# A change to a kernel

A Trainium2 kernel in Tile. Each change is traced through the code before it is run; then its result is given, and at the end why.

## The inputs

From the reference program:

~~~python
D_MODEL = 1024
BATCH = 1
SEQ = 256
DEPTH = 2
HEAD_DIM = 64
N_A_LAYERS = DEPTH // 2
N_B_LAYERS = DEPTH - N_A_LAYERS
DIFF_HEADS = D_MODEL // (2 * HEAD_DIM)
DIL_GROUPS = ((128, 1), (512, 4), (2048, 16))
N_GROUPS = len(DIL_GROUPS)
DIL_HEADS = D_MODEL // HEAD_DIM
D_FF = 4 * D_MODEL
ROPE_THETA = 10000.0
BLOCK = 128
LAM_STD = 0.1
EPS = 1e-6
kernel_name = 'yoco_diffattn_dilated_hybrid'
_drawn_inputs = setup_inputs
def setup_inputs(seed: int = 0) -> dict:
    key = jax.random.key(seed)
    ks = jax.random.split(key, 21)
    f32 = jnp.float32
    nA, nB, G, D = N_A_LAYERS, N_B_LAYERS, N_GROUPS, HEAD_DIM
    def w(k, shape, fan_in):
        return jax.random.normal(k, shape, f32) * (fan_in ** -0.5)
    def gain(k, shape):
        return 1.0 + 0.02 * jax.random.normal(k, shape, f32)
    return {
        'x': jax.random.normal(ks[0], (BATCH, SEQ, D_MODEL), f32),
        'a_norm': gain(ks[1], (nA, D_MODEL)),
        'a_w_qkv': w(ks[2], (nA, D_MODEL, 3 * D_MODEL), D_MODEL),
        'a_q_gain': gain(ks[3], (nA, D)),
        'a_k_gain': gain(ks[4], (nA, D)),
        'a_lam_q1': LAM_STD * jax.random.normal(ks[5], (nA, D), f32),
        'a_lam_k1': LAM_STD * jax.random.normal(ks[6], (nA, D), f32),
        'a_lam_q2': LAM_STD * jax.random.normal(ks[7], (nA, D), f32),
        'a_lam_k2': LAM_STD * jax.random.normal(ks[8], (nA, D), f32),
        'a_sub_gain': gain(ks[9], (nA, 2 * D)),
        'a_w_o': w(ks[10], (nA, D_MODEL, D_MODEL), D_MODEL),
        'kv_norm': gain(ks[11], (D_MODEL,)),
        'kv_w': w(ks[12], (D_MODEL, 2 * G * DIL_HEADS * D), D_MODEL),
        'kv_k_gain': gain(ks[13], (G, D)),
        'b_norm': gain(ks[14], (nB, D_MODEL)),
        'b_w_q': w(ks[15], (nB, D_MODEL, G * DIL_HEADS * D), D_MODEL),
        'b_q_gain': gain(ks[16], (nB, G, D)),
        'b_w_o': w(ks[17], (nB, DIL_HEADS * D, D_MODEL), DIL_HEADS * D),
        'm_norm': gain(ks[18], (DEPTH, D_MODEL)),
        'm_w_up': w(ks[19], (DEPTH, D_MODEL, D_FF), D_MODEL),
        'm_w_down': w(ks[20], (DEPTH, D_FF, D_MODEL), D_FF),
    }
def setup_inputs(seed=0):
    import zlib
    import numpy as np
    out = dict(_drawn_inputs(seed))
    spreads = {}
    factors = {'a_q_gain': 3.164,
     'a_k_gain': 4.032,
     'a_lam_q1': 8.0,
     'a_sub_gain': 3.535,
     'kv_norm': 8.0,
     'kv_k_gain': 8.0,
     'b_norm': 8.0,
     'b_q_gain': 8.0,
     'm_norm': 2.679}
    for name, (base, spread) in spreads.items():
        noise = np.random.default_rng([zlib.crc32(name.encode()), seed]).standard_normal(out[name].shape)
        drawn = base * np.exp(spread * noise) if base else spread * noise
        out[name] = __import__('jax').numpy.asarray(drawn.astype(out[name].dtype))
    for name, factor in factors.items():
        out[name] = (out[name] * factor).astype(out[name].dtype)
    return out
~~~

## The kernel

This version passes the check below. Parts that the changes do not touch are left out, as marked.

~~~python
import math
from contextlib import ExitStack
import numpy as np
import concourse.bass as bass
import concourse.tile as tile
from concourse import mybir
from concourse._compat import with_exitstack
F32 = mybir.dt.float32
F32R = mybir.dt.float32r
AF = mybir.ActivationFunctionType
ALU = mybir.AluOpType
AX = mybir.AxisListType
P = 128
S = 256
NT = S // P
DM = 1024
KT = DM // P
HD = 64
NH = DM // HD
HP = NH // 2
G = 3
DILATION = (1, 4, 16)
SPAN = 128
DFF = 4 * DM
FC = 256
NFC = DFF // FC
EPS = 1e-6
# ... lines 28 to 39 stand in the diff
        self.dma = 0
    def fetch(self):
        while self.dma < len(self.chunks) and self.dma < self.half // 2 + self.bufs:
            src, n = self.chunks[self.dma]
            t = self.pool.tile([P, WSLOT], F32, name="raw", tag="raw")
            if self.dma == 0:
                for i in range(2):
                    sl = slice(i * (n // 2), (i + 1) * (n // 2))
                    self.nc.sync.dma_start(t[:, sl], src[:, sl])
            else:
                self.nc.sync.dma_start(t[:, :n], src)
            self.raw[self.dma] = t
# ... lines 52 to 61 stand in the diff
        self.nc.scalar.activation(hi[:, :n], raw, AF.Copy)
        self.nc.vector.tensor_tensor(lo[:, :n], raw, hi[:, :n].bitcast(F32), op=ALU.subtract)
        self.half += 1
        self.fetch()
        return True
    def get(self, c, i):
        while self.half <= 2 * c + i:
            assert self.split_half()
        return self.parts[c, i]
    def release(self, c, i):
        self.done = 2 * c + i + 1
    def pump(self):
        for _ in range(2):
            if self.half < self.done + AHEAD:
                self.split_half()
@with_exitstack
def trunk(ctx, tc, a):
    nc = tc.nc
    const = ctx.enter_context(tc.tile_pool(name="const", bufs=1))
    wpool = ctx.enter_context(tc.tile_pool(name="wpool", bufs=3))
    hpool = ctx.enter_context(tc.tile_pool(name="hpool", bufs=1))
    small = ctx.enter_context(tc.tile_pool(name="small", bufs=6))
    wk = ctx.enter_context(tc.tile_pool(name="wk", bufs=2))
# ... lines 85 to 87 left out
    def wps():
        return banks.tile([P, 512], F32, name="wps", tag="bank")
    chunks, at = [], {}
    def plan(key, src, n):
        at[key] = len(chunks)
        chunks.append((src, n))
    def plan_mlp(layer):
        for j in range(NFC + 1):
            if j < NFC:
                plan(("up", layer, j), a["wup"][layer, j], KT * FC)
            if j > 0:
                plan(("dn", layer, j - 1), a["wdn"][layer, j - 1], 2 * DM)
    for hd in range(KT):
        for i in range(2):
            plan(("A", hd, i), a["wA"][hd, i], 4 * 384)
    for i in range(4):
        plan(("oA", i), a["woA"][i], 2 * DM)
    plan_mlp(0)
    for hp in range(HP):
        for i in range(3):
            for j in range(2):
                plan(("B", hp, i, j), a["wB"][hp, i, j], 4 * 384)
# ... lines 110 to 150 stand in the diff
        lprod = wk.tile([P, 2, HD], F32, name="lprod", tag="T")
        nc.vector.tensor_tensor(lprod, lamv[:, :, 0, :], lamv[:, :, 1, :], op=ALU.mult)
        ls = const.tile([P, 4], F32, name="ls")
        nc.vector.reduce_sum(ls[:, 0:2], lprod, axis=AX.X)
        le = const.tile([P, 2], F32, name="le")
        nc.scalar.activation(le, ls[:, 0:2], AF.Exp)
        nc.vector.tensor_tensor(ls[:, 2:3], le[:, 1:2], le[:, 0:1], op=ALU.subtract)
        nc.vector.tensor_scalar(nlam, ls[:, 2:3], -LAM_INIT, None, op0=ALU.add)
        nc.vector.tensor_scalar(sgain, gcol[:, 5 * KT:5 * KT + 1], 1.0 - LAM_INIT, None, op0=ALU.mult)
    active = []
    def tick():
        W.pump()
# ... lines 163 to 168 left out
            except StopIteration:
                active.remove(ent)
    def start(gen):
        ent = [gen, 0]
        active.append(ent)
        return ent
# ... lines 175 to 181 stand in the diff
                                 accum_out=ssx[:, n * NT + t:n * NT + t + 1])
    def rms(ssx, name, square):
        ss = small.tile([P, 8], F32, name="ssum", tag="ssum")
        nc.vector.tensor_tensor(ss[:, :NT], ssx[:, 0:NT], ssx[:, NT:2 * NT], op=ALU.add)
        ms = small.tile([P, 8], F32, name="ms", tag="ms")
        nc.vector.tensor_scalar(ms[:, :NT], ss[:, :NT], 1.0 / DM, EPS, op0=ALU.mult, op1=ALU.add)
        r = const.tile([P, 2 * NT], F32, name=name)
        if square:
            nc.vector.reciprocal(r[:, :NT], ms[:, :NT])
        else:
# ... lines 192 to 198 stand in the diff
            for k in range(2):
                kt = 4 * n + 2 * q + k
                for t in range(NT):
                    nc.tensor.transpose(ps[:, k * S + t * P:k * S + (t + 1) * P],
                                        x[:, t, kt * P:(kt + 1) * P], ident)
            pss.append(ps)
        for gi, hi, lo in outs:
            for q in range(2):
                kts = [(k, 4 * n + 2 * q + k) for k in range(2)]
                for k, kt in kts:
                    g = gcol[:, gi * KT + kt:gi * KT + kt + 1]
                    nc.scalar.activation(hi[:, kt, :], pss[q][:, k * S:(k + 1) * S], AF.Copy, scale=g)
                for k, kt in kts:
                    g = gcol[:, gi * KT + kt:gi * KT + kt + 1]
                    nc.vector.scalar_tensor_tensor(lo[:, kt, :], pss[q][:, k * S:(k + 1) * S], g,
                                                   hi[:, kt, :].bitcast(F32), op0=ALU.mult, op1=ALU.subtract)
    def pair_tiles(tag):
        hi = hpool.tile([P, KT, S], F32R, name=f"{tag}h", tag=f"{tag}h")
        lo = hpool.tile([P, KT, S], F32R, name=f"{tag}l", tag=f"{tag}l")
        return hi, lo
    def gemm_half(pss, h, key, j, i, n):
        hh, hl = h
        wh, wl = W.get(at[(*key, j)], i)
        for t in range(NT):
            tok = slice(t * P, (t + 1) * P)
            ps = pss[t][:, :n]
            for k in range(2):
                kt = 4 * j + 2 * i + k
                c = slice(k * n, (k + 1) * n)
                nc.tensor.matmul(ps, hh[:, kt, tok], wh[:, c], start=kt == 0, stop=False)
                nc.tensor.matmul(ps, hh[:, kt, tok], wl[:, c], start=False, stop=False)
                nc.tensor.matmul(ps, hl[:, kt, tok], wh[:, c], start=False, stop=kt == KT - 1)
        W.release(at[(*key, j)], i)
    def gemm(h, key, n):
        pss = [accum() for _ in range(NT)]
        for j in range(2):
            for i in range(2):
                gemm_half(pss, h, key, j, i, n)
# ... lines 237 to 254 stand in the diff
        nc.vector.tensor_scalar(ms[:, :nsub], ss[:, :nsub], 1.0 / HD, eps, op0=ALU.mult, op1=ALU.add)
        u = T[:, 0]
        t1 = T[:, 1, :n]
        swapped = bass.AP(tensor=t1.tensor, offset=t1.offset + HD // 2,
                          ap=[t1.ap[0], [HD, nsub], [-(HD // 2), 2], [1, HD // 2]])
        nc.gpsimd.tensor_tensor(
            u[:, :n].rearrange("p (h a d) -> p h a d", a=2, d=HD // 2),
            T[:, 0, :n].rearrange("p (h a d) -> p h a d", a=2, d=HD // 2), swapped, op=ALU.add)
        f = small.tile([P, 8], F32, name="f", tag="f")
        nc.gpsimd.tensor_tensor(f[:, :nsub], ms[:, :nsub], half[:, :nsub], op=ALU.pow)
        qn = wk.tile([P, 384], F32, name="qn", tag="qn", bufs=6)
        nc.gpsimd.tensor_tensor(
            qn[:, :n].rearrange("p (h d) -> p h d", d=HD), u[:, :n].rearrange("p (h d) -> p h d", d=HD),
            f[:, :nsub, None].to_broadcast([P, nsub, HD]), op=ALU.mult)
        return qn
    def split(out_hi, out_lo, ps):
        nc.scalar.activation(out_hi, ps, AF.Copy)
        nc.vector.tensor_tensor(out_lo, ps, out_hi.bitcast(F32), op=ALU.subtract)
    def scores(ps, qh, ql, kh, kl, rows, qs, ks):
# ... lines 274 to 307 stand in the diff
            add(t, 0)
# ... lines 309 to 321 stand in the diff
            self.key, self.oh, self.ol = key, oh, ol
            self.acc = [[accum() for _ in range(2)] for _ in range(NT)]
        def mm(self, kt, t, n):
            wh, wl = W.get(at[(self.key, kt // 2)], kt % 2)
            tok = slice(t * P, (t + 1) * P)
            c = slice(n * 512, (n + 1) * 512)
            ps = self.acc[t][n]
            nc.tensor.matmul(ps, self.oh[:, kt, tok], wh[:, c], start=kt == 0, stop=False)
            nc.tensor.matmul(ps, self.oh[:, kt, tok], wl[:, c], start=False, stop=False)
            nc.tensor.matmul(ps, self.ol[:, kt, tok], wh[:, c], start=False, stop=kt == KT - 1)
        def body(self, kt):
            for t in range(NT):
# ... lines 334 to 336 left out
            W.release(at[(self.key, kt // 2)], kt % 2)
        def group(self, t, n):
            for kt in (6, 7):
                self.mm(kt, t, n)
            if t == 1 and n == 1:
                W.release(at[(self.key, 3)], 1)
# ... lines 343 to 345 left out
    class Mlp:
        def __init__(self, layer, h):
            self.layer, self.h = layer, h
            self.ps = [None, None]
        def up_mm(self, j, f, kts):
            wh, wl = W.get(at[("up", self.layer, j)], f)
            o = self.ps[f]
            for kt in kts:
                c = slice(kt * P, (kt + 1) * P)
                nc.tensor.matmul(o, wh[:, c], self.h[0][:, kt, :], start=kt == 0, stop=False)
# ... lines 356 to 368 stand in the diff
            if i == 0:
                self.ps = [wps()[:, :S], wps()[:, :S]]
            for f in range(2):
                self.up_mm(0, f, range(4 * i, 4 * i + 4))
                tick()
            if i == 1:
                W.release(at[("up", self.layer, 0)], 1)
                self.u = self.relu2([(self.ps[f], slice(f * S, (f + 1) * S)) for f in range(2)])
        def up(self, j):
            ps = wps()
            self.ps = [ps[:, f * S:(f + 1) * S] for f in range(2)]
            for f in range(2):
                self.up_mm(j, f, range(KT))
                W.release(at[("up", self.layer, j)], f)
                if f == 0:
                    tick()
            u = self.relu2([(ps, slice(0, 512))])
            tick()
            return u
        def down_mm(self, j, u, f, t, n):
            dh, dl = W.get(at[("dn", self.layer, j)], f)
            uh, ul = u
            tok = slice(f * S + t * P, f * S + (t + 1) * P)
            c = slice(n * 512, (n + 1) * 512)
            first, last = j == 0 and f == 0, j == NFC - 1 and f == 1
# ... lines 394 to 397 left out
        def run(self, rr):
            self.rr = rr
            u = self.u
            self.acc = [[accum() for _ in range(2)] for _ in range(NT)]
            for j in range(1, NFC):
# ... lines 403 to 406 left out
                for f in range(2):
                    for t in range(NT):
                        for n in range(2):
                            self.down_mm(j - 1, u, f, t, n)
                    W.release(at[("dn", self.layer, j - 1)], f)
                    tick()
                u = nu
        def group(self, t, n):
            for i in range(2):
                for f in range(2):
                    self.down_mm(NFC - 2 + i, self.tail[i], f, t, n)
            if t == 1 and n == 1:
                W.release(at[("dn", self.layer, NFC - 1)], 1)
# ... lines 420 to 463 stand in the diff
        oss = small.tile([P, 2], F32, name="oss", tag="oss")
        for q in range(2):
            nc.scalar.activation(oc[:, q, :], orow[:, q, :], AF.Square, accum_out=oss[:, q:q + 1])
        ms = small.tile([P, 8], F32, name="ms", tag="ms")
        nc.vector.scalar_tensor_tensor(ms[:, :2], oss, 1.0 / P, cf[:, :, 1], op0=ALU.mult, op1=ALU.add)
        ors = small.tile([P, 2], F32, name="ors", tag="ors")
        nc.gpsimd.tensor_tensor(ors, ms[:, :2], half[:, :2], op=ALU.pow)
        for q in range(2):
            nc.scalar.activation(orow[:, q, :], orow[:, q, :], AF.Copy, scale=ors[:, q:q + 1])
# ... lines 473 to 536 stand in the diff
    gens = []
    for hd in range(KT):
        vt = wk.tile([P, NT, 2, P], F32R, name="v", tag="v", bufs=3)
        qns = []
# ... lines 541 to 547 stand in the diff
        tick()
# ... lines 549 to 555 stand in the diff
        op.body(kt)
    for kt in (6, 7):
        finish(gens[kt])
    h = pair_tiles("hT")
# ... lines 560 to 565 stand in the diff
    ssx = small.tile([P, 4], F32, name="ssx", tag="ssx")
    acc0 = []
    def first_B(i):
        if i == 0:
            acc0.extend([accum(), accum()])
        for j in range(2):
# ... lines 572 to 574 left out
    boundary(mlp.group, mlp.add, [(3, *hq), (2, *hk)], ssx, first_B)
    rb = rms(ssx, "rB", False)
    oh, ol = pair_tiles("oT")
    gens = []
    for hp in range(HP):
        rows = [[None] * NT, [None] * NT]
        vts = []
        for i, hx in ((0, hq), (1, hk), (2, hk)):
            pss = acc0 if hp == 0 and i == 0 else gemm(hx, ("B", hp, i), 384)
# ... lines 584 to 590 stand in the diff
                    nc.scalar.activation(vt[:, :, 0, :], psv, AF.Copy, scale=rb[t])
                    nc.vector.scalar_tensor_tensor(vt[:, :, 1, :], psv, rb[t], vt[:, :, 0, :].bitcast(F32),
# ... lines 593 to 599 stand in the diff
        op.body(kt)
    for kt in (6, 7):
        finish(gens[kt])
    h = pair_tiles("hT")
    ssx = small.tile([P, 4], F32, name="ssx", tag="ssx")
    mlp = Mlp(1, h)
    boundary(op.group, op.add, [(4, *h)], ssx, mlp.first)
    mlp.run(rms(ssx, "rM1", True))
    out = a["out"].rearrange("(t p) d -> p t d", p=P)
    for t in range(NT):
        for n in range(2):
            mlp.group(t, n)
            mlp.add(t, n)
            nc.sync.dma_start(out[:, t, n * 512:(n + 1) * 512], x[:, t, n * 512:(n + 1) * 512])
def _consts():
    f32 = np.float32
    inv = f32(1.0) / (f32(10000.0) ** (np.arange(0, HD, 2, dtype=f32) / f32(HD)))
# ... lines 617 to 631 stand in the diff
        [col(i["a_norm"][0]), col(i["m_norm"][0]), col(i["kv_norm"]), col(i["b_norm"][0]), col(i["m_norm"][1]),
         np.asarray(i["a_sub_gain"][0])[:, None]], axis=1)
    a["ghead"] = np.concatenate(
        [np.asarray(i["a_q_gain"]), np.asarray(i["a_k_gain"]), np.asarray(i["b_q_gain"])[0],
         np.asarray(i["kv_k_gain"])], axis=0)
    a["lamv"] = np.stack([np.stack([i["a_lam_q1"][0], i["a_lam_k1"][0]]),
                          np.stack([i["a_lam_q2"][0], i["a_lam_k2"][0]])])
    w = np.asarray(i["a_w_qkv"])[0].reshape(2, 4, P, 3, KT, P)
    a["wA"] = w.transpose(4, 0, 2, 1, 3, 5).reshape(KT, 2, P, 4 * 384)
    def kt2(w):
        return np.asarray(w).reshape(4, 2, P, DM).transpose(0, 2, 1, 3).reshape(4, P, 2 * DM)
# ... lines 643 to 650 stand in the diff
    a["wup"] = up.transpose(0, 3, 2, 4, 1, 5).reshape(2, NFC, P, KT * FC)
    dn = np.asarray(i["m_w_down"]).reshape(2, NFC, 2, P, DM)
    a["wdn"] = dn.transpose(0, 1, 3, 2, 4).reshape(2, NFC, P, 2 * DM)
    return {k: np.ascontiguousarray(v) for k, v in a.items()}
def kernel(**inputs):
# ... lines 656 to 658 left out
    nc = bacc.Bacc("TRN2", target_bir_lowering=False, num_devices=1)
    aps = {n: nc.dram_tensor(f"in_{n}", v.shape, mybir.dt.from_np(v.dtype), kind="ExternalInput").ap()
           for n, v in arrays.items()}
    aps["out"] = nc.dram_tensor("out_x", (S, DM), F32, kind="ExternalOutput").ap()
    with tile.TileContext(nc) as tc:
# ... lines 664 to 667 stand in the diff
~~~

## The check

Each version is built for the chip and then run in the instruction-level simulator with its race detector on. The run must end, and the outputs must be finite and agree with the reference within bounds. A version can fail by a data race, a semaphore race, a deadlock, NaN or inf, wrong values, a read of memory that it has not written, or a refusal by the build. The simulator fills memory that was never written with NaN and refuses most reads of bytes that still belong to an earlier tile. Tile gives a tile its slot at its first write; tiles of one tag take their slots in the order in which the code first writes them, while other ready work may be reordered; a deadlock over slots is found when the kernel is built.

## Change 1, to the kernel above

~~~diff
--- before.py
+++ after.py
@@ -28,12 +28,14 @@
 NEG = -1.0e30
 LAM_INIT = 0.8 - 0.6 * math.exp(-0.3 * 0)
 WSLOT = 2048
-AHEAD = 5
+ORDER = np.arange(S).reshape(HD, 2, 2).transpose(1, 0, 2).reshape(S)
+AHEAD = 4
+SUB = ((2, 0, 1), (3, 4, 5))
 YA = (2, 2, 3, 2, 3)
 YB = (2, 2, 2, 2, 3, 3)
 class Weights:
-    def __init__(self, nc, pool, chunks, bufs):
-        self.nc, self.pool, self.chunks, self.bufs = nc, pool, chunks, bufs
+    def __init__(self, nc, pool, chunks, bufs, halves):
+        self.nc, self.pool, self.chunks, self.bufs, self.halves = nc, pool, chunks, bufs, halves
         self.raw, self.parts = {}, {}
         self.half = 0
         self.done = 0
@@ -52,10 +54,10 @@
             self.dma += 1
     def split_half(self):
         c, i = divmod(self.half, 2)
-        if c >= len(self.chunks) or self.half >= self.done + 2 * self.bufs:
+        if c >= len(self.chunks) or self.half >= self.done + self.halves:
             return False
-        hi = self.pool.tile([P, WSLOT // 2], F32R, name="whi", tag="whi", bufs=2 * self.bufs)
-        lo = self.pool.tile([P, WSLOT // 2], F32R, name="wlo", tag="wlo", bufs=2 * self.bufs)
+        hi = self.pool.tile([P, WSLOT // 2], F32R, name="whi", tag="whi", bufs=self.halves)
+        lo = self.pool.tile([P, WSLOT // 2], F32R, name="wlo", tag="wlo", bufs=self.halves)
         self.parts[c, i] = hi, lo
         n = self.chunks[c][1] // 2
         raw = self.raw[c][:, i * n:(i + 1) * n]
@@ -110,41 +112,44 @@
     for i in range(4):
         plan(("oB", i), a["woB"][i], 2 * DM)
     plan_mlp(1)
-    W = Weights(nc, wpool, chunks, 3)
-    x = const.tile([P, NT, DM], F32, name="x")
+    W = Weights(nc, wpool, chunks, 3, 5)
+    x0 = hpool.tile([P, NT, DM], F32, name="x0", tag="hKh")
     xin = a["x"].rearrange("(t p) d -> p t d", p=P)
     ident = const.tile([P, P], F32, name="ident")
     nc.sync.dma_start(ident, a["ident"])
     gcol = const.tile([P, 5 * KT + 1], F32, name="gcol")
-    nc.sync.dma_start(x[:, :, 0:512], xin[:, :, 0:512])
+    nc.sync.dma_start(x0[:, :, 0:512], xin[:, :, 0:512])
     nc.sync.dma_start(gcol, a["gcol"])
-    nc.sync.dma_start(x[:, :, 512:], xin[:, :, 512:])
+    nc.sync.dma_start(x0[:, :, 512:], xin[:, :, 512:])
     W.fetch()
-    gr = wk.tile([P, 12, HD], F32, name="gr", tag="sm1")
+    x = const.tile([P, NT, DM], F32, name="x")
+    gr = wk.tile([P, 16, HD], F32, name="gr", tag="sm")
     ghead = gr[:, 0:8, :]
     nc.gpsimd.dma_start(ghead, a["ghead"][None, :, :].to_broadcast([P, 8, HD]))
-    rope = gr[:, 8:12, :].rearrange("p (t c) d -> p t c d", t=NT)
+    rope = gr[:, 8:16, :].rearrange("p (o t c) d -> p o t c d", o=2, t=NT)
     nc.gpsimd.dma_start(rope, a["rope"])
     lamv = wk.tile([P, 2, 2, HD], F32, name="lamv", tag="T")
     nc.gpsimd.dma_start(lamv, a["lamv"][None, :, :, :].to_broadcast([P, 2, 2, HD]))
-    mask = const.tile([P, 11 * P], F32, name="mask")
-    nc.gpsimd.dma_start(mask, a["mask"])
+    mask = const.tile([P, 10, P], F32, name="mask")
+    nc.gpsimd.dma_start(mask, a["mask"].rearrange("p (b k) -> p b k", k=P))
+    nc.gpsimd.dma_start(x, a["xp"].rearrange("(t p) d -> p t d", p=P))
     half = const.tile([P, 8], F32, name="half")
     nc.gpsimd.memset(half, -0.5)
-    tabA = const.tile([P, NT, 2, 4, HD], F32, name="tabA")
-    tabB = const.tile([P, 2, NT, 2, G, HD], F32, name="tabB")
+    tabA = hpool.tile([P, NT, 2, 4, HD], F32, name="tabA", tag="tabA")
+    tabB = const.tile([P, 2, NT, 2, 5, HD], F32, name="tabB")
     def tables_A():
         for t in range(NT):
             for i in range(2):
                 nc.gpsimd.tensor_tensor(
-                    tabA[:, t, :, 2 * i:2 * i + 2, :], rope[:, t, :, None, :].to_broadcast([P, 2, 2, HD]),
+                    tabA[:, t, :, 2 * i:2 * i + 2, :], rope[:, 0, t, :, None, :].to_broadcast([P, 2, 2, HD]),
                     ghead[:, None, i:i + 1, :].to_broadcast([P, 2, 2, HD]), op=ALU.mult)
     def tables_B():
         for t in range(NT):
             for i in range(2):
-                nc.gpsimd.tensor_tensor(
-                    tabB[:, i, t], rope[:, t, :, None, :].to_broadcast([P, 2, G, HD]),
-                    ghead[:, None, 2 + G * i:2 + G * (i + 1), :].to_broadcast([P, 2, G, HD]), op=ALU.mult)
+                for e, g, n in ((0, 1, 2), (2, 0, 3)):
+                    nc.gpsimd.tensor_tensor(
+                        tabB[:, i, t, :, e:e + n, :], rope[:, 1, t, :, None, :].to_broadcast([P, 2, n, HD]),
+                        ghead[:, None, 2 + G * i + g:2 + G * i + g + n, :].to_broadcast([P, 2, n, HD]), op=ALU.mult)
     nlam = const.tile([P, 1], F32, name="nlam")
     sgain = const.tile([P, 1], F32, name="sgain")
     def lambda_():
@@ -175,7 +180,7 @@
     def finish(ent):
         while ent in active:
             tick()
-    def square_sums(ssx, n):
+    def square_sums(ssx, x, n):
         for t in range(NT):
             junk = wk.tile([P, 768], F32, name="junk", tag="T")
             nc.scalar.activation(junk[:, :512], x[:, t, n * 512:(n + 1) * 512], AF.Square,
@@ -192,7 +197,7 @@
             nc.gpsimd.tensor_tensor(r[:, :NT], ms[:, :NT], half[:, :NT], op=ALU.pow)
             nc.vector.tensor_scalar(r[:, NT:], ms[:, :NT], EPS, None, op0=ALU.mult)
         return [r[:, t:t + 1] for t in range(2 * NT)]
-    def make_hT(n, outs):
+    def make_hT(x, n, outs):
         pss = []
         for q in range(2):
             ps = wps()
@@ -237,18 +242,16 @@
                 if not (j == 1 and i == 1):
                     tick()
         return pss
+    def windows(tab):
+        return bass.AP(tensor=tab.tensor, offset=tab.offset, ap=[tab.ap[0], [2 * HD, 2], [1, 3 * HD]])
     def qk_rows(ps, nsub, eps, tabs):
         n = nsub * HD
         sq = wk.tile([P, 384], F32, name="sq", tag="sq")
         nc.scalar.activation(sq[:, :n], ps[:, :n], AF.Square)
         T = wk.tile([P, 2, 384], F32, name="T", tag="T")
         for cs in range(2):
-            tab, rep = tabs[cs]
-            d = [P, nsub // rep, rep, HD]
-            nc.vector.tensor_tensor(
-                T[:, cs, :n].rearrange("p (g h d) -> p g h d", h=rep, d=HD),
-                ps[:, :n].rearrange("p (g h d) -> p g h d", h=rep, d=HD),
-                tab[:, :, None, :].to_broadcast(d), op=ALU.mult)
+            nc.vector.tensor_tensor(T[:, cs, :n].rearrange("p (h d) -> p h d", h=2),
+                                    ps[:, :n].rearrange("p (h d) -> p h d", h=2), tabs[cs], op=ALU.mult)
         ss = small.tile([P, 8], F32, name="ss", tag="ss")
         nc.vector.reduce_sum(ss[:, :nsub], sq[:, :n].rearrange("p (h d) -> p h d", d=HD), axis=AX.X)
         ms = small.tile([P, 8], F32, name="ms", tag="ms")
@@ -274,34 +277,11 @@
         nc.tensor.matmul(ps, qh[rows, qs], kh[rows, ks], start=True, stop=False)
         nc.tensor.matmul(ps, qh[rows, qs], kl[rows, ks], start=False, stop=False)
         nc.tensor.matmul(ps, ql[rows, qs], kh[rows, ks], start=False, stop=True)
-    Q0, Q1 = slice(0, P), slice(P, S)
-    K0 = slice(S, S + P)
+    def block(b):
+        return slice(b * P, (b + 1) * P)
     KALL = slice(S, 2 * S)
     def masked(out, ps, m, init, mx):
         nc.vector.tensor_tensor_reduce(out, ps, m, 1.0, init, ALU.add, ALU.max, mx)
-    def softmax_exp(sm, mx, den):
-        nm = small.tile([P, 1], F32, name="nm", tag="nm")
-        nc.vector.tensor_scalar(nm, mx, -(HD ** -0.5), None, op0=ALU.mult)
-        nc.scalar.activation(sm, sm, AF.Exp, bias=nm, scale=HD ** -0.5, accum_out=den)
-    def transposed_pair(qns, g):
-        tp = wps()
-        for i, (tiles, c) in enumerate(qns):
-            for t in range(NT):
-                nc.tensor.transpose(tp[:, i * S + t * P:i * S + (t + 1) * P],
-                                    tiles[t][:, c + g * P:c + (g + 1) * P], ident)
-        th = wk.tile([P, 512], F32R, name="th", tag="th", bufs=3)
-        tl = wk.tile([P, 512], F32R, name="tl", tag="tl", bufs=3)
-        split(th, tl, tp)
-        return th, tl
-    def transposed_probs(q0, q1):
-        pp = wps()
-        nc.tensor.transpose(pp[:, 0:P], q0, ident)
-        nc.tensor.transpose(pp[:, P:2 * P], q1[:, 0:P], ident)
-        nc.tensor.transpose(pp[:, 2 * P:3 * P], q1[:, P:2 * P], ident)
-        ph = wk.tile([P, 384], F32R, name="ph", tag="ph", bufs=3)
-        pl = wk.tile([P, 384], F32R, name="pl", tag="pl", bufs=3)
-        split(ph, pl, pp[:, :384])
-        return ph, pl
     def boundary(group, add, outs, ssx, first):
         for t in range(NT):
             group(t, 0)
@@ -309,13 +289,13 @@
             tick()
         group(0, 1)
         add(0, 1)
-        make_hT(0, outs)
-        square_sums(ssx, 0)
+        make_hT(x, 0, outs)
+        square_sums(ssx, x, 0)
         group(1, 1)
         add(1, 1)
         first(0)
-        make_hT(1, outs)
-        square_sums(ssx, 1)
+        make_hT(x, 1, outs)
+        square_sums(ssx, x, 1)
         first(1)
     class OutProj:
         def __init__(self, key, oh, ol):
@@ -356,13 +336,13 @@
                 nc.tensor.matmul(o, wh[:, c], self.h[1][:, kt, :], start=False, stop=False)
                 nc.tensor.matmul(o, wl[:, c], self.h[0][:, kt, :], start=False, stop=kt == KT - 1)
         def relu2(self, srcs):
-            rl = wk.tile([P, 512], F32, name="rl", tag="sm1")
+            rl = wk.tile([P, 512], F32, name="rl", tag="sm")
             for src, sl in srcs:
                 nc.scalar.activation(rl[:, sl], src, AF.Relu)
             sq = wk.tile([P, 512], F32, name="usq", tag="T")
             nc.vector.tensor_tensor(sq, rl, rl, op=ALU.mult)
-            uh = wk.tile([P, 512], F32R, name="uh", tag="th", bufs=3)
-            ul = wk.tile([P, 512], F32R, name="ul", tag="tl", bufs=3)
+            uh = wk.tile([P, 512], F32R, name="uh", tag="ph")
+            ul = wk.tile([P, 512], F32R, name="ul", tag="pl")
             split(uh, ul, sq)
             return uh, ul
         def first(self, i):
@@ -420,44 +400,57 @@
         def add(self, t, n):
             xs = x[:, t, n * 512:(n + 1) * 512]
             nc.vector.scalar_tensor_tensor(xs, self.acc[t][n], self.rr[t], xs, op0=ALU.mult, op1=ALU.add)
-    def attn_A(hd, qns, vt, oh, ol):
+    def attn_A(hd, qr, kr, vt, oh, ol):
         yield YA[0]
-        th, tl = transposed_pair([(qns, 0), (qns, P)], 0)
+        tp = wps()
+        for i, (tiles, c) in enumerate(((qr, 0), (kr, P))):
+            for t in range(NT):
+                nc.tensor.transpose(tp[:, i * S + t * P:i * S + (t + 1) * P], tiles[t][:, c:c + P], ident)
+        th = wk.tile([P, 512], F32R, name="th", tag="th")
+        tl = wk.tile([P, 512], F32R, name="tl", tag="tl")
+        split(th, tl, tp)
         yield YA[1]
         mx = small.tile([P, 4], F32, name="mx", tag="mx")
         den = small.tile([P, 2, 2], F32, name="den", tag="den")
-        sm1 = wk.tile([P, 2, 2 * P], F32, name="sm1", tag="sm1")
-        sm0 = wk.tile([P, 2, P], F32, name="sm0", tag="sm0")
+        sm = wk.tile([P, 2, 3 * P], F32, name="smA", tag="sm")
         for c in range(2):
             rows = slice(c * HD, (c + 1) * HD)
             sc = wps()
-            scores(sc[:, 0:S], th, tl, th, tl, rows, Q1, KALL)
-            scores(sc[:, S:S + P], th, tl, th, tl, rows, Q0, K0)
-            masked(sm1[:, c, :], sc[:, 0:S], mask[:, 9 * P:11 * P], -3e38, mx[:, c:c + 1])
-            masked(sm0[:, c, :], sc[:, S:S + P], mask[:, 6 * P:7 * P], -3e38, mx[:, 2 + c:3 + c])
+            scores(sc[:, 0:S], th, tl, th, tl, rows, block(1), KALL)
+            scores(sc[:, S:S + P], th, tl, th, tl, rows, block(0), slice(S, S + P))
+            masked(sm[:, c, 0:S], sc[:, 0:S], mask[:, 8:10, :].rearrange("p b k -> p (b k)"),
+                   -3e38, mx[:, 2 + c:3 + c])
+            masked(sm[:, c, S:S + P], sc[:, S:S + P], mask[:, 9, :], -3e38, mx[:, c:c + 1])
+        nm = small.tile([P, 4], F32, name="nm", tag="nm")
+        nc.vector.tensor_scalar(nm, mx, -(HD ** -0.5), None, op0=ALU.mult)
         for c in range(2):
-            softmax_exp(sm1[:, c, :], mx[:, c:c + 1], den[:, 1, c:c + 1])
-            softmax_exp(sm0[:, c, :], mx[:, 2 + c:3 + c], den[:, 0, c:c + 1])
+            for q, cols in ((1, slice(0, S)), (0, slice(S, S + P))):
+                nc.scalar.activation(sm[:, c, cols], sm[:, c, cols], AF.Exp, bias=nm[:, 2 * q + c:2 * q + c + 1],
+                                     scale=HD ** -0.5, accum_out=den[:, q, c:c + 1])
         cf = small.tile([P, 2, 2], F32, name="cf", tag="cf")
         nc.vector.reciprocal(cf[:, :, 0], den[:, :, 1])
-        nc.vector.tensor_tensor(cf[:, :, 0], cf[:, :, 0], den[:, :, 0], op=ALU.mult)
-        nc.vector.tensor_scalar(cf[:, :, 0], cf[:, :, 0], nlam, None, op0=ALU.mult)
+        nc.vector.scalar_tensor_tensor(cf[:, :, 0], cf[:, :, 0], nlam, den[:, :, 0], op0=ALU.mult, op1=ALU.mult)
         nc.vector.scalar_tensor_tensor(cf[:, :, 1], den[:, :, 0], EPS, den[:, :, 0], op0=ALU.mult, op1=ALU.mult)
-        for i, sm in ((1, sm1), (0, sm0)):
-            nc.vector.scalar_tensor_tensor(sm[:, 0, :], sm[:, 1, :], cf[:, i, 0:1], sm[:, 0, :],
+        for q, cols in ((1, slice(0, S)), (0, slice(S, S + P))):
+            nc.vector.scalar_tensor_tensor(sm[:, 0, cols], sm[:, 1, cols], cf[:, q, 0:1], sm[:, 0, cols],
                                            op0=ALU.mult, op1=ALU.add)
         yield YA[2]
-        ph, pl = transposed_probs(sm0[:, 0, :], sm1[:, 0, :])
+        pp = wps()
+        for i in range(3):
+            nc.tensor.transpose(pp[:, block(i)], sm[:, 0, block(i)], ident)
+        ph = wk.tile([P, 3, P], F32R, name="phA", tag="ph")
+        pl = wk.tile([P, 3, P], F32R, name="plA", tag="pl")
+        split(ph, pl, pp[:, :384].rearrange("p (b q) -> p b q", b=3))
         yield YA[3]
         po = wps()
         for q in range(2):
             o2 = po[:, q * 2 * P:(q + 1) * 2 * P]
             for j in range(q + 1):
-                b = slice((2 * j + q - j) * P, (2 * j + q - j + 1) * P)
+                b = j if q else 2
                 nc.tensor.matmul(o2, ph[:, b], vt[:, j], start=j == 0, stop=False)
                 nc.tensor.matmul(o2, pl[:, b], vt[:, j], start=False, stop=j == q)
         pov = po.rearrange("p (q l d) -> p q l d", q=2, l=2)
-        oc = wk.tile([P, 2, P], F32, name="oc", tag="ot")
+        oc = wk.tile([P, 2, P], F32, name="oc", tag="sq")
         nc.scalar.activation(oc, pov[:, :, 1, :], AF.Copy)
         orow = wk.tile([P, 2, P], F32, name="orow", tag="oT")
         nc.vector.tensor_tensor(orow, pov[:, :, 0, :], oc, op=ALU.add)
@@ -473,64 +466,104 @@
         yield YA[4]
         pt = wps()
         for q in range(2):
-            nc.tensor.transpose(pt[:, q * P:(q + 1) * P], orow[:, q, :], ident)
-        nc.scalar.activation(oh[:, hd, :], pt[:, :S], AF.Copy, scale=sgain)
-        nc.vector.scalar_tensor_tensor(ol[:, hd, :], pt[:, :S], sgain, oh[:, hd, :].bitcast(F32),
-                                       op0=ALU.mult, op1=ALU.subtract)
-    def attn_B(hp, qn, kn, vts, oh, ol):
+            nc.tensor.transpose(pt[:, block(q)], orow[:, q, :], ident)
+        ptv = pt[:, :S].rearrange("p (m h l) -> p h m l", h=2, l=2)
+        for t in range(NT):
+            o = oh[:, hd, block(t)].rearrange("p (m l) -> p m l", l=2)
+            nc.scalar.activation(o, ptv[:, t], AF.Copy, scale=sgain)
+            nc.vector.scalar_tensor_tensor(ol[:, hd, block(t)].rearrange("p (m l) -> p m l", l=2), ptv[:, t], sgain,
+                                           o.bitcast(F32), op0=ALU.mult, op1=ALU.subtract)
+    def attn_B(hp, qr, kr, vts, kd, oh, ol):
+        def both(hh):
+            tp = wps()
+            for i, tiles in enumerate((qr, kr)):
+                for t in range(NT):
+                    c = 4 * hh * HD
+                    nc.tensor.transpose(tp[:, i * S + t * P:i * S + (t + 1) * P], tiles[t][:, c:c + P], ident)
+            q2 = wk.tile([P, 2, S], F32R, name="q2", tag="q2", bufs=1)
+            nc.scalar.activation(q2[:, 0], tp[:, :S], AF.Copy)
+            for g in range(2):
+                rows = slice(g * HD, (g + 1) * HD)
+                nc.scalar.activation(kd[rows, 0, :, g, :], tp[rows, S:].rearrange("p (b k) -> p b k", b=NT), AF.Copy)
+            nc.vector.tensor_tensor(q2[:, 1], tp[:, :S], q2[:, 0].bitcast(F32), op=ALU.subtract)
+            for g in range(2):
+                rows = slice(g * HD, (g + 1) * HD)
+                nc.vector.tensor_tensor(kd[rows, 1, :, g, :], tp[rows, S:].rearrange("p (b k) -> p b k", b=NT),
+                                        kd[rows, 0, :, g, :].bitcast(F32), op=ALU.subtract)
+            return q2
         yield YB[0]
-        ths = [transposed_pair([(qn, 0), (kn, 0)], g) for g in range(G)]
+        tp = wps()
+        for i, tiles in enumerate((qr, kr)):
+            for t in range(NT):
+                nc.tensor.transpose(tp[:, i * S + t * P:i * S + (t + 1) * P], tiles[t][:, P:2 * P], ident)
+        th = wk.tile([P, 512], F32R, name="th", tag="th")
+        tl = wk.tile([P, 512], F32R, name="tl", tag="tl")
+        split(th, tl, tp)
+        q2 = both(0)
         yield YB[1]
-        oT = wk.tile([P, S], F32, name="oT", tag="oT")
         sms = []
         for hh in range(2):
             rows = slice(hh * HD, (hh + 1) * HD)
-            mx = small.tile([P, 4], F32, name="mx", tag="mx")
-            den = small.tile([P, 4], F32, name="den", tag="den")
-            sm1 = wk.tile([P, G, 2 * P], F32, name="sm1", tag="sm1")
-            sm0 = wk.tile([P, G, P], F32, name="sm0", tag="sm0")
-            sa, sb, sz = wps(), wps(), wps()
-            for g in range(G):
-                th, tl = ths[g]
-                dst = sa[:, g * S:(g + 1) * S] if g < 2 else sb[:, :S]
-                scores(dst, th, tl, th, tl, rows, Q1, KALL)
-                scores(sz[:, g * P:(g + 1) * P], th, tl, th, tl, rows, Q0, K0)
-            masked(sm1[:, 0:2, :].rearrange("p g k -> p (g k)"), sa, mask[:, 0:512], -3e38, mx[:, 0:1])
-            masked(sm1[:, 2, :], sb[:, :S], mask[:, 512:768], mx[:, 0:1], mx[:, 1:2])
-            masked(sm0.rearrange("p g k -> p (g k)"), sz[:, :384], mask[:, 6 * P:9 * P], -3e38, mx[:, 2:3])
-            softmax_exp(sm1, mx[:, 1:2], den[:, 0:1])
-            softmax_exp(sm0, mx[:, 2:3], den[:, 1:2])
-            rd = small.tile([P, 2], F32, name="rd2", tag="rd2")
-            nc.vector.reciprocal(rd, den[:, 0:2])
-            nc.scalar.activation(sm1, sm1, AF.Copy, scale=rd[:, 0:1])
-            nc.scalar.activation(sm0, sm0, AF.Copy, scale=rd[:, 1:2])
-            sms.append((sm0, sm1))
+            mx = small.tile([P, 2], F32, name="mx", tag="mx")
+            den = small.tile([P, 2], F32, name="den", tag="den")
+            sm = wk.tile([P, 2, 4 * P], F32, name="sm", tag="sm")
+            for b in range(2):
+                sc = wps()
+                scores(sc[:, 0:S], th, tl, th, tl, rows, block(b), KALL)
+                s2 = sc[:, S:]
+                nc.tensor.matmul(s2, q2[:, 0, block(b)], kd[:, 0, b].rearrange("p g k -> p (g k)"),
+                                 start=True, stop=False)
+                nc.tensor.matmul(s2, q2[:, 0, block(b)], kd[:, 1, b].rearrange("p g k -> p (g k)"),
+                                 start=False, stop=False)
+                nc.tensor.matmul(s2, q2[:, 1, block(b)], kd[:, 0, b].rearrange("p g k -> p (g k)"),
+                                 start=False, stop=True)
+                masked(sm[:, b, :], sc, mask[:, 4 * b:4 * b + 4, :].rearrange("p b k -> p (b k)"),
+                       -3e38, mx[:, b:b + 1])
+            if hh == 0:
+                q2 = both(1)
+            nm = small.tile([P, 2], F32, name="nm", tag="nm")
+            nc.vector.tensor_scalar(nm, mx, -(HD ** -0.5), None, op0=ALU.mult)
+            for b in range(2):
+                nc.scalar.activation(sm[:, b, :], sm[:, b, :], AF.Exp, bias=nm[:, b:b + 1], scale=HD ** -0.5,
+                                     accum_out=den[:, b:b + 1])
+            rd = small.tile([P, 2], F32, name="rd", tag="rd")
+            nc.vector.reciprocal(rd, den)
+            for b in range(2):
+                nc.scalar.activation(sm[:, b, :], sm[:, b, :], AF.Copy, scale=rd[:, b:b + 1])
+            sms.append(sm)
             yield YB[2 + hh]
+        oT = wk.tile([P, S], F32, name="oT", tag="oT")
         for hh in range(2):
             rows = slice(hh * HD, (hh + 1) * HD)
-            sm0, sm1 = sms[hh]
-            pr = [transposed_probs(sm0[:, g, :], sm1[:, g, :]) for g in range(G)]
+            ph = wk.tile([P, 2, 4, P], F32R, name="ph", tag="ph")
+            pl = wk.tile([P, 2, 4, P], F32R, name="pl", tag="pl")
+            for b in range(2):
+                pp = wps()
+                for i in range(4):
+                    nc.tensor.transpose(pp[:, block(i)], sms[hh][:, b, block(i)], ident)
+                split(ph[:, b], pl[:, b], pp.rearrange("p (i q) -> p i q", i=4))
             yield YB[4 + hh]
             po = wps()
-            for g in range(G):
-                ph, pl = pr[g]
-                for j in ((0, 1) if g == 0 else (1, 0)):
-                    o, b = ((po[:, 0:S], slice(0, S)), (po[:, P:S], slice(S, S + P)))[j]
-                    lhs = vts[j][:, 2 * g + hh].rearrange("p l d -> p (l d)")
-                    last = g == G - 1 and j == 0
-                    nc.tensor.matmul(o, lhs, ph[:, b], start=g == 0 and j == 0, stop=False,
-                                     skip_group_check=True)
-                    nc.tensor.matmul(o, lhs, pl[:, b], start=False, stop=last, skip_group_check=True)
-            ot = wk.tile([P, S], F32, name="ot", tag="ot")
+            pv = po[:, :S].rearrange("p (b q) -> p b q", b=2)
+            lhs = [[vts[j][:, SUB[hh][g]].rearrange("p l d -> p (l d)") for j in range(NT)] for g in range(G)]
+            steps = [(pv, lhs[0][0], lambda p: p[:, :, 0, :])]
+            for g in (1, 2):
+                for b in range(2):
+                    steps.append((po[:, block(b)], lhs[g][b], lambda p, b=b, g=g: p[:, b, 1 + g, :]))
+            steps.append((pv, lhs[0][1], lambda p: p[:, :, 1, :]))
+            for i, (o, l, f) in enumerate(steps):
+                nc.tensor.matmul(o, l, f(ph), start=i == 0, stop=False, skip_group_check=True)
+                nc.tensor.matmul(o, l, f(pl), start=False, stop=i == len(steps) - 1, skip_group_check=True)
+            ot = wk.tile([P, S], F32, name="ot", tag="sq")
             nc.scalar.activation(ot[rows, :], po[HD:2 * HD, :S], AF.Copy)
             nc.vector.tensor_tensor(oT[rows, :], po[0:HD, :S], ot[rows, :], op=ALU.add)
         split(oh[:, hp, :], ol[:, hp, :], oT)
     h = pair_tiles("hT")
     ssx = small.tile([P, 4], F32, name="ssx", tag="ssx")
-    make_hT(0, [(0, *h)])
-    square_sums(ssx, 0)
-    make_hT(1, [(0, *h)])
-    square_sums(ssx, 1)
+    make_hT(x0, 0, [(0, *h)])
+    square_sums(ssx, x0, 0)
+    make_hT(x0, 1, [(0, *h)])
+    square_sums(ssx, x0, 1)
     ra = rms(ssx, "rA", False)
     tables_A()
     oh, ol = pair_tiles("oT")
@@ -541,7 +574,7 @@
         pss = gemm(h, ("A", hd), 384)
         for t in range(NT):
             ps = pss[t]
-            qns.append(qk_rows(ps, 4, ra[NT + t], [(tabA[:, t, c], 1) for c in range(2)]))
+            qns.append(qk_rows(ps, 4, ra[NT + t], [tabA[:, t, c].rearrange("p (h g) d -> p h (g d)", h=2) for c in range(2)]))
             nc.scalar.activation(vt[:, t, 0, :], ps[:, 256:384], AF.Copy, scale=ra[t])
             nc.vector.scalar_tensor_tensor(vt[:, t, 1, :], ps[:, 256:384], ra[t],
                                            vt[:, t, 0, :].bitcast(F32), op0=ALU.mult, op1=ALU.subtract)
@@ -549,7 +582,7 @@
         if hd == 0:
             lambda_()
             tables_B()
-        gens.append(start(attn_A(hd, qns, vt, oh, ol)))
+        gens.append(start(attn_A(hd, qns, qns, vt, oh, ol)))
     op = OutProj("oA", oh, ol)
     for kt in range(6):
         finish(gens[kt])
@@ -560,6 +593,8 @@
     ssx = small.tile([P, 4], F32, name="ssx", tag="ssx")
     mlp = Mlp(0, h)
     boundary(op.group, op.add, [(1, *h)], ssx, mlp.first)
+    kd = hpool.tile([P, 2, NT, 2, P], F32R, name="kd", tag="tabA")
+    nc.gpsimd.memset(kd.bitcast(F32), 0.0)
     mlp.run(rms(ssx, "rM0", True))
     hq = pair_tiles("hT")
     hk = pair_tiles("hK")
@@ -584,7 +619,7 @@
             for t in range(NT):
                 ps = pss[t]
                 if i < 2:
-                    rows[i][t] = qk_rows(ps, 2 * G, rb[NT + t], [(tabB[:, i, t, c], 2) for c in range(2)])
+                    rows[i][t] = qk_rows(ps, 2 * G, rb[NT + t], [windows(tabB[:, i, t, c]) for c in range(2)])
                 else:
                     vt = wk.tile([P, 2 * G, 2, HD], F32R, name="v", tag="v", bufs=3)
                     psv = ps[:, :384].rearrange("p (g d) -> p g d", d=HD)
@@ -593,7 +628,7 @@
                                                    op0=ALU.mult, op1=ALU.subtract)
                     vts.append(vt)
             tick()
-        gens.append(start(attn_B(hp, rows[0], rows[1], vts, oh, ol)))
+        gens.append(start(attn_B(hp, rows[0], rows[1], vts, kd, oh, ol)))
     op = OutProj("oB", oh, ol)
     for kt in range(6):
         finish(gens[kt])
@@ -617,15 +652,22 @@
     ang = np.arange(S, dtype=f32)[:, None] * inv[None, :]
     c, s = np.cos(ang), np.sin(ang)
     rope = np.stack([np.concatenate([c, c], 1), np.concatenate([s, -s], 1)], 1)
-    rope = np.ascontiguousarray(rope.reshape(NT, P, 2, HD).transpose(1, 0, 2, 3)).astype(f32)
-    d = np.arange(S)[:, None] - np.arange(S)[None, :]
+    rope = np.stack([rope.reshape(NT, P, 2, HD), rope[ORDER].reshape(NT, P, 2, HD)])
+    rope = np.ascontiguousarray(rope.transpose(2, 0, 1, 3, 4)).reshape(P, 8, HD).astype(f32)
+    d = ORDER[:, None] - ORDER[None, :]
     m = [np.where((d >= 0) & (d % r == 0) & (d <= SPAN * r), 0.0, NEG).astype(f32) for r in DILATION]
-    causal = np.where(d >= 0, 0.0, NEG).astype(f32)
-    mask = np.concatenate([x[P:, :] for x in m] + [x[:P, :P] for x in m] + [causal[P:, :]], axis=1)
+    tok = np.arange(S)
+    causal = np.where(tok[P:, None] >= tok[None, :], 0.0, NEG).astype(f32)
+    mask = []
+    for b in range(NT):
+        blk = slice(b * P, (b + 1) * P)
+        mask += [m[0][blk], m[1][blk, blk], m[2][blk, blk]]
+    mask = np.concatenate(mask + [causal], axis=1)
     return {"ident": np.eye(P, dtype=f32), "rope": rope, "mask": np.ascontiguousarray(mask)}
 def _layout(i):
     a = dict(_consts())
     a["x"] = np.asarray(i["x"])[0]
+    a["xp"] = a["x"][ORDER]
     def col(g):
         return np.asarray(g).reshape(KT, P).T
     a["gcol"] = np.concatenate(
@@ -643,8 +685,9 @@
     a["woA"] = kt2(i["a_w_o"][0])
     a["woB"] = kt2(i["b_w_o"][0])
     def heads(w):
-        w = np.asarray(w).reshape(2, 4, P, G, HP, P)
-        return w.transpose(4, 0, 2, 1, 3, 5).reshape(HP, 2, P, 4 * 384)
+        w = np.asarray(w).reshape(2, 4, P, G, HP, 2, HD).transpose(4, 0, 2, 1, 5, 3, 6)
+        order = sorted((SUB[h][g], h, g) for h in range(2) for g in range(G))
+        return np.stack([w[:, :, :, :, h, g] for _, h, g in order], axis=4).reshape(HP, 2, P, 4 * 384)
     kv = np.asarray(i["kv_w"])
     a["wB"] = np.stack([heads(i["b_w_q"][0]), heads(kv[:, :G * DM]), heads(kv[:, G * DM:])], axis=1)
     up = np.asarray(i["m_w_up"]).reshape(2, KT, P, NFC, FC // P, P)
@@ -664,4 +707,6 @@
         if True:
             trunk(tc, aps)
     r = run_bass_kernel_spmd(nc, [{f"in_{n}": v for n, v in arrays.items()}], core_ids=[0])
-    return r.results[0]["out_x"].reshape(1, S, DM)
+    out = np.empty((1, S, DM), np.float32)
+    out[0, ORDER] = r.results[0]["out_x"]
+    return out
~~~

### Trace

1. The hunks, in order.
- Constants: `ORDER`, `AHEAD` 4, `SUB`. `Weights` takes `halves`=5; whi/wlo go from 6 slots to 5.
- Setup: `x0` (tag hKh), `x` now from `xp`, `gr` 16 rows (tag sm), mask [P,10,P], `tabA` in hpool, `tabB` five entries.
- `square_sums` and `make_hT` take x. `qk_rows` takes ready views, with `windows`.
- `softmax_exp`, `transposed_pair`, `transposed_probs` removed. uh/ul move to tags ph/pl, two slots.
- `attn_A`: one `sm`, permuted `oh` write. `attn_B`: `q2` (one slot), `kd` (tag tabA), packed scores and probabilities.
- Host: rope, mask, xp, `heads`, output scatter.

2. Does ORDER justify block-local keys? `arange(256).reshape(64,2,2).transpose(1,0,2)` gives block h the tokens 4m+2h+l. Block 0 holds residues 0 and 1 mod 4; block 1 holds 2 and 3. Dilations 4 and 16 need equal residues mod 4, so every allowed key lies in the query's block. Dilation 1 keeps all 256 keys. Per b the mask is 256+128+128=512 columns, twice, plus causal 256: 1280=10·128. Every row admits its own token.

3. Do weights, gains and V agree on positions? SUB sorts to (h,g) = (0,1),(0,2),(0,0),(1,0),(1,1),(1,2). `tabB` entries are g1,g2,g0,g1,g2. Window 0 reads entries 0..2, window 1 entries 2..4; these are exactly positions 0..2 and 3..5. Gain index 2+3i+g stays in 2..7 of 8. Columns P:2P are positions 2,3: group 0 of both heads, at rows hh·64. Columns 4·hh·64 begin positions 0,1 or 4,5: groups 1,2 of head hh. V uses `SUB[hh][g]`. Consistent.

4. Are kd's off-diagonal bytes written? `nc.gpsimd.memset(kd.bitcast(F32), 0.0)` covers all 1024 words. The four writes into `kd[rows, part, :, g, :]` fill only the rows of g. With q2 of 128 rows, columns g·128.. get only group g's product. GpSimd writes SBUF, which is legal. Zero is unaffected by rounding to F32R. tabA is also 1024 words and its last reader, the hd=7 `qk_rows`, precedes the memset, so the slot passes over.

5. Can another hp overwrite kd or q2 early? Three gemms give 3·(3+1)=12 ticks between starts. both(0) falls near tick 2, hh=0 and both(1) near 4, hh=1 scores near 6. The next generator starts after 12. In hh=0, both(1) comes after the six q2/kd matmuls in code, so the tracked WAR orders them. The middle and last hp repeat this; `finish` drains the last ones.

6. Slots. sm: two tiles per B generator, last transposes about tick 11, next first write about 16. In A starts are 4 apart: th lives 2→4, sm 4→7, ph 7→9, orow 9→12 against the next at 13. Two slots each suffice. MLP: u(j−1) and u(j) are live together, two slots; the lines that build `tail` are left out, but `group` reads two pairs. qn: 6 slots; the next hp's i=1 rows, near tick 7, need slots freed by both(1) near tick 4. vt's three slots and YB are unchanged, and its readers still end in the last PV step; no new step before that needs a later tile.

7. Weight halves. The largest unreleased span is `Mlp.group`: dn14 and dn15, four halves, done..done+3, within `done + 5`. OutProj holds halves 6 and 7, and `group(1, 1)` releases before `first(0)`. Mlp.first holds two. The assertion in `get` holds.

8. Space, bytes per partition, small tiles rounded to 32. const: 512+192+8192+5120+32+10240+256=24544. wpool: 24576+40960=65536. hpool: 49152+4096=53248. small, twelve tags: 2304. wk: T 6144, sq 3072, qn 9216, v 9216, sm 8192, th/tl 8192, ph/pl 16384, oT 2048, q2 2048 = 64512. Sum 210144. The Trainium skill's SBUF page leaves about 208 KiB, 212992. The same count of the passing version is 212704, so the total shrinks.

9. attn_A values. sm columns 0:S are query block 1, S:S+P block 0. `mask[:, 8:10]` is causal[P:,:]; `mask[:, 9]` is its diagonal block. mx and nm columns are 2q+c in both uses; den is [q,c]. PV picks j for q=1 and 2 for q=0. The output view `p (m h l) -> p h m l` puts token 4m+2h+l at block h, place 2m+l, which is ORDER. ra comes from x0 in natural order and serves only natural-order rows. The residual uses xp, rope table 1 is permuted, and the host scatters with ORDER.

10. PSUM bits in B's `po`. Step 0 starts over all 256 columns; every later matmul has start=False and adds. In `sc` the second start=True follows the first group's last matmul; the Trainium skill's PSUM page says it clears bits, not data, so finished scores survive. Each output lies in one bank.

11. Is x0 read before it is filled or overtaken? Both halves are loaded by DMA into x0 before make_hT reads them; hk takes tag hKh only after x0's readers. `oc`/`ot` share tag sq with short lives; ot writes the same rows it reads.

12. The rope load: the destination view is [P,2,2,2,64], the source [P,8,64]. Both hold 512 words per partition in identical contiguous order, so values land correctly. Whether `dma_start` demands equal ranks is not printed, and the Trainium skill does not say. This and the F32 memset feeding an F32R operand are the two build risks.

13. No printed line gives a race, stall, unwritten read or wrong index. The riskiest new access is kd, shared by all heads; the full memset and the 12-tick spacing close it. The forecast is a pass, with a build refusal at the rope load as the main alternative.

Verdict before the run: it passes the check (chance of passing: 70 in 100).

### Result

The version passed the check.

## Why change 1 passed

A near version was refused by the build:

~~~text
AssertionError: matmul: the stationary operand (lhsT) lowers to [[384, 128], [192, 2], [1, 64]], which must be a [K, M] pattern with exactly one free dimension (got 3 dims including the partition dim); slice or rearrange lhsT so its free dims merge (the compiler back end: "RHS AP can only have one free dimension")
  line 619, in trunk: pss = acc0 if hp == 0 and i == 0 else gemm(hx, ("B", hp, i), 384)
  line 241, in gemm: tick()
  line 171, in tick: ent[1] = next(ent[0]) - 1
  line 499, in attn_B: nc.tensor.transpose(tp[:, i * S + t * P:i * S + (t + 1) * P], v, ident)
~~~

From that version to this one (the hunks that bear on the fault; one other is left out):

~~~diff
--- before.py
+++ after.py
@@ -31,4 +31,5 @@
 ORDER = np.arange(S).reshape(HD, 2, 2).transpose(1, 0, 2).reshape(S)
 AHEAD = 4
+SUB = ((2, 0, 1), (3, 4, 5))
 YA = (2, 2, 3, 2, 3)
 YB = (2, 2, 2, 2, 3, 3)
@@ -136,5 +137,5 @@
     nc.gpsimd.memset(half, -0.5)
     tabA = hpool.tile([P, NT, 2, 4, HD], F32, name="tabA", tag="tabA")
-    tabB = const.tile([P, 2, NT, 2, G, HD], F32, name="tabB")
+    tabB = const.tile([P, 2, NT, 2, 5, HD], F32, name="tabB")
     def tables_A():
         for t in range(NT):
@@ -146,7 +147,8 @@
         for t in range(NT):
             for i in range(2):
-                nc.gpsimd.tensor_tensor(
-                    tabB[:, i, t], rope[:, 1, t, :, None, :].to_broadcast([P, 2, G, HD]),
-                    ghead[:, None, 2 + G * i:2 + G * (i + 1), :].to_broadcast([P, 2, G, HD]), op=ALU.mult)
+                for e, g, n in ((0, 1, 2), (2, 0, 3)):
+                    nc.gpsimd.tensor_tensor(
+                        tabB[:, i, t, :, e:e + n, :], rope[:, 1, t, :, None, :].to_broadcast([P, 2, n, HD]),
+                        ghead[:, None, 2 + G * i + g:2 + G * i + g + n, :].to_broadcast([P, 2, n, HD]), op=ALU.mult)
     nlam = const.tile([P, 1], F32, name="nlam")
     sgain = const.tile([P, 1], F32, name="sgain")
@@ -241,4 +243,6 @@
                     tick()
         return pss
+    def windows(tab):
+        return bass.AP(tensor=tab.tensor, offset=tab.offset, ap=[tab.ap[0], [2 * HD, 2], [1, 3 * HD]])
     def qk_rows(ps, nsub, eps, tabs):
         n = nsub * HD
@@ -247,10 +251,6 @@
         T = wk.tile([P, 2, 384], F32, name="T", tag="T")
         for cs in range(2):
-            tab, rep = tabs[cs]
-            d = [P, rep, nsub // rep, HD]
-            nc.vector.tensor_tensor(
-                T[:, cs, :n].rearrange("p (h g d) -> p h g d", h=rep, d=HD),
-                ps[:, :n].rearrange("p (h g d) -> p h g d", h=rep, d=HD),
-                tab[:, None, :, :].to_broadcast(d), op=ALU.mult)
+            nc.vector.tensor_tensor(T[:, cs, :n].rearrange("p (h d) -> p h d", h=2),
+                                    ps[:, :n].rearrange("p (h d) -> p h d", h=2), tabs[cs], op=ALU.mult)
         ss = small.tile([P, 8], F32, name="ss", tag="ss")
         nc.vector.reduce_sum(ss[:, :nsub], sq[:, :n].rearrange("p (h d) -> p h d", d=HD), axis=AX.X)
@@ -479,5 +479,5 @@
             for i, tiles in enumerate((qr, kr)):
                 for t in range(NT):
-                    c = (G * hh + 1) * HD
+                    c = 4 * hh * HD
                     nc.tensor.transpose(tp[:, i * S + t * P:i * S + (t + 1) * P], tiles[t][:, c:c + P], ident)
             q2 = wk.tile([P, 2, S], F32R, name="q2", tag="q2", bufs=1)
@@ -496,6 +496,5 @@
         for i, tiles in enumerate((qr, kr)):
             for t in range(NT):
-                v = tiles[t].rearrange("p (h g d) -> p h g d", h=2, d=HD)[:, :, 0, :]
-                nc.tensor.transpose(tp[:, i * S + t * P:i * S + (t + 1) * P], v, ident)
+                nc.tensor.transpose(tp[:, i * S + t * P:i * S + (t + 1) * P], tiles[t][:, P:2 * P], ident)
         th = wk.tile([P, 512], F32R, name="th", tag="th")
         tl = wk.tile([P, 512], F32R, name="tl", tag="tl")
@@ -547,5 +546,5 @@
             po = wps()
             pv = po[:, :S].rearrange("p (b q) -> p b q", b=2)
-            lhs = [[vts[j][:, G * hh + g].rearrange("p l d -> p (l d)") for j in range(NT)] for g in range(G)]
+            lhs = [[vts[j][:, SUB[hh][g]].rearrange("p l d -> p (l d)") for j in range(NT)] for g in range(G)]
             steps = [(pv, lhs[0][0], lambda p: p[:, :, 0, :])]
             for g in (1, 2):
@@ -621,5 +620,5 @@
                 ps = pss[t]
                 if i < 2:
-                    rows[i][t] = qk_rows(ps, 2 * G, rb[NT + t], [(tabB[:, i, t, c], 2) for c in range(2)])
+                    rows[i][t] = qk_rows(ps, 2 * G, rb[NT + t], [windows(tabB[:, i, t, c]) for c in range(2)])
                 else:
                     vt = wk.tile([P, 2 * G, 2, HD], F32R, name="v", tag="v", bufs=3)
@@ -687,6 +686,7 @@
     a["woB"] = kt2(i["b_w_o"][0])
     def heads(w):
-        w = np.asarray(w).reshape(2, 4, P, G, HP, 2, HD)
-        return w.transpose(4, 0, 2, 1, 5, 3, 6).reshape(HP, 2, P, 4 * 384)
+        w = np.asarray(w).reshape(2, 4, P, G, HP, 2, HD).transpose(4, 0, 2, 1, 5, 3, 6)
+        order = sorted((SUB[h][g], h, g) for h in range(2) for g in range(G))
+        return np.stack([w[:, :, :, :, h, g] for _, h, g in order], axis=4).reshape(HP, 2, P, 4 * 384)
     kv = np.asarray(i["kv_w"])
     a["wB"] = np.stack([heads(i["b_w_q"][0]), heads(kv[:, :G * DM]), heads(kv[:, G * DM:])], axis=1)
~~~

Change 1 reorders the head-group pairs (only group 2 of head 1 keeps its old position, 5), so weights, gains and V must all use the same positions. `SUB = ((2, 0, 1), (3, 4, 5))` puts group 0 of both heads at positions 2 and 3. `heads` sorts the weight columns by it. `tabB` holds groups 1, 2, 0, 1, 2, and `windows`, stepping 2·64 words, reads entries 0..2 and 2..4, which are the six positions in order. V is read through `SUB[hh][g]`. The Q/K slices follow: `P:2P` is the group-0 pair, and `c = 4 * hh * HD` gives positions 0,1 or 4,5, groups 1 and 2 of one head.

The near version kept order (h, g) and took group 0 through `rearrange(...)[:, :, 0, :]`. That lowers to `[[384, 128], [192, 2], [1, 64]]`: two runs of 64, 192 words apart, which cannot merge. The message states the rule: the stationary operand must have exactly one free dimension. `tiles[t][:, P:2 * P]` is one run of 128, so the build accepts it. Reordering the positions makes that slice correct as well as legal.

Block-local keys hold because ORDER puts residues 0,1 mod 4 in one block and 2,3 in the other. In `kd`, the memset leaves zeros off the diagonal, so each 128-row product keeps one group per column half.

The trace in hindsight. The forecast was right. Step 3 decided it: it traced SUB through `tabB`, the windows, the Q/K slices and V, though it did not name the one-free-dimension rule that the slice `P:2P` also satisfies. The byte sums in step 8 recount to 210144 and 212704. The tick numbers in steps 5 and 6 rest on left-out lines of `tick` and are approximate. Step 6 closes the three `v` slots as unchanged and never counts them against two tiles per head pair; the accepted build settles that no slot deadlock arises. The result also settles the doubts of step 12: the rope load with unequal ranks and the F32 memset under an F32R tile both build. Behaviour on a chip: not run.

To carry over. When head columns are reordered so that a TensorE transpose can read a pair, check that its data operand is one mergeable free run per partition, and that weights, gain tables, score slices and V all use the same position map.
